# Hybrid stick-breaking attention and state-space layer with adaptive norm and projections

A Trainium2 kernel in Tile, and a series of changes to it. Each change is traced through the code, then its result is given.

The kernel normalises and modulates `x`, projects it with weights split into a rounded high part and a residual (three matmuls per product), and feeds two branches: a causal attention built from sigmoids and a running product, and a chunked state-space scan after a short convolution. Python generators for the branches are interleaved by `weave`, which always advances the part with the smallest share of its weight done, so the code order of the two streams is fixed when the kernel is traced. `out_ssm` projects the state-space half into `t2_d`, then the final loop projects the attention half, adds both, normalises and stores. Tiles share slots by tag: `sp` has eight `big`, four `bc`, three `v` and three `be`, two `at`, and one `th`, while PSUM banks come from `pj` (three), `pz`, `pt` and `pv`. The framework derives all semaphores; the one-column marker copies serve to set when a tile takes its slot.

## The inputs

The reference program's inputs, by name, type and shape:

~~~text
x: float32 [1, 1024, 1024]
c: float32 [1, 1024]
w_ada: float32 [1, 1024, 3072]
b_ada: float32 [1, 3072]
norm_in_gain: float32 [1, 1024]
w_in: float32 [1, 1024, 6672]
conv_w: float32 [1, 4, 1536]
conv_b: float32 [1, 1536]
dt_bias: float32 [1, 16]
a_log: float32 [1, 16]
d_skip: float32 [1, 16]
sb_norm_gain: float32 [1, 1024]
ssm_norm_gain: float32 [1, 1024]
w_out: float32 [1, 2048, 1024]
norm_f_gain: float32 [1024]
~~~

## The kernel

This version passes the check below.

~~~python
from contextlib import ExitStack
import concourse.bass as bass
import concourse.tile as tile
from concourse import mybir
from concourse.masks import make_identity
from concourse._compat import with_exitstack
F32 = mybir.dt.float32
F32R = mybir.dt.float32r
AF = mybir.ActivationFunctionType
ALU = mybir.AluOpType
AX = mybir.AxisListType
P = 128
S = 1024
D = 1024
KT = 8
TB = 8
HALF = 512
DP = 6672
EPS = 1e-6
C_Q, C_K, C_V, C_Z, C_XBC, C_DT, C_ZS = 0, 1024, 2048, 3072, 4096, 5632, 5648
@with_exitstack
def hybrid_layer_kernel(
    ctx: ExitStack,
    tc: tile.TileContext,
    x: bass.AP,
    c: bass.AP,
    w_ada: bass.AP,
    b_ada: bass.AP,
    norm_in_gain: bass.AP,
    w_in: bass.AP,
    conv_w: bass.AP,
    conv_b: bass.AP,
    dt_bias: bass.AP,
    a_log: bass.AP,
    d_skip: bass.AP,
    sb_norm_gain: bass.AP,
    ssm_norm_gain: bass.AP,
    w_out: bass.AP,
    norm_f_gain: bass.AP,
    out: bass.AP,
):
    nc = tc.nc
    V, A, G, T, SP = nc.vector, nc.scalar, nc.gpsimd, nc.tensor, nc.sync
    cp = ctx.enter_context(tc.tile_pool(name="cp", bufs=1))
    hp = ctx.enter_context(tc.tile_pool(name="hp", bufs=1))
    wp = ctx.enter_context(tc.tile_pool(name="wp", bufs=2))
    sp = ctx.enter_context(tc.tile_pool(name="sp", bufs=2))
    dr = ctx.enter_context(tc.tile_pool(name="dr", bufs=1, space=bass.MemoryType.DRAM))
    pj = ctx.enter_context(tc.tile_pool(name="pj", bufs=3, space=bass.MemoryType.PSUM))
    pz = ctx.enter_context(tc.tile_pool(name="pz", bufs=2, space=bass.MemoryType.PSUM))
    pt = ctx.enter_context(tc.tile_pool(name="pt", bufs=2, space=bass.MemoryType.PSUM))
    pv = ctx.enter_context(tc.tile_pool(name="pv", bufs=1, space=bass.MemoryType.PSUM))
    uid = [0]
    def mk(pool, tag, shape, dtype=F32, bufs=None):
        uid[0] += 1
        kw = {} if bufs is None else {"bufs": bufs}
        return pool.tile(shape, dtype, tag=tag, name=f"{tag}_{uid[0]}", **kw)
    def const(name, shape, dtype=F32):
        return cp.tile(shape, dtype, tag=name, name=name)
    def big(dtype=F32):
        return mk(sp, "big", [P, S], dtype, bufs=8)
    def bank(pool, tag):
        return mk(pool, tag, [P, HALF])
    rows = mk(sp, "cbm", [P, 2, P], bufs=2)[:, 0, :]
    SP.dma_start(rows[0:8, :], c.rearrange("o (k p) -> (o k) p", p=P))
    SP.dma_start(rows[8:24, :], b_ada[:, 0:2048].rearrange("o (k p) -> (o k) p", p=P))
    SP.dma_start(rows[24:32, :], norm_in_gain.rearrange("o (k p) -> (o k) p", p=P))
    ident = const("ident", [P, P])
    make_identity(nc, ident)
    ones = const("ones", [P, P])
    G.memset(ones, 1.0)
    eps_t = const("eps_t", [P, 2])
    G.memset(eps_t[:, 0:1], EPS)
    G.memset(eps_t[:, 1:2], 4.0 * EPS)
    pr = bank(pv, "pv")
    T.transpose(pr[:, :32], rows[0:32, :], ident[0:32, 0:32])
    cols = const("cols", [P, P])
    V.tensor_copy(cols[:, 0:32], pr[:, :32])
    cact = const("cact", [P, 8])
    A.activation(cact, cols[:, 0:8], AF.Tanh, scale=0.5)
    V.scalar_tensor_tensor(cact, cact, 1.0, cols[:, 0:8], op0=ALU.add, op1=ALU.mult)
    V.tensor_scalar_mul(cact, cact, 0.5)
    def late_consts():
        tri = const("tri", [P, P])
        G.affine_select(out=tri, in_=ones, compare_op=ALU.is_ge, fill=0.0, base=0,
                        pattern=[[1, P]], channel_multiplier=-1)
        tmp4 = mk(sp, "st", [P, 4, P], bufs=2)
        trigt = tmp4[:, 0, :]
        G.affine_select(out=trigt, in_=ones, compare_op=ALU.is_gt, fill=0.0, base=0,
                        pattern=[[-1, P]], channel_multiplier=1)
        rowb = tmp4[:, 1, :]
        G.dma_start(rowb[0:48, :], conv_w.rearrange("o t (k p) -> (o t k) p", p=P))
        G.dma_start(rowb[48:60, :], conv_b.rearrange("o (k p) -> (o k) p", p=P))
        G.dma_start(rowb[60:68, :], sb_norm_gain.rearrange("o (k p) -> (o k) p", p=P))
        G.dma_start(rowb[68:76, :], ssm_norm_gain.rearrange("o (k p) -> (o k) p", p=P))
        dsk = const("dsk", [8, 2])
        G.dma_start(dsk, d_skip.rearrange("o (k e) -> (o k) e", e=2))
        dtb = const("dtb", [P, 16])
        G.dma_start(dtb, dt_bias.broadcast_to([P, 16]))
        alog = const("alog", [P, 16])
        G.dma_start(alog, a_log.broadcast_to([P, 16]))
        dsk_rows = tmp4[0:8, 2, :]
        V.tensor_copy(dsk_rows.rearrange("k (e r) -> k e r", e=2),
                      dsk.unsqueeze(2).broadcast_to([8, 2, 64]))
        pr = bank(pv, "pv")
        T.transpose(pr[:, :76], rowb[0:76, :], ident[0:76, 0:76])
        V.tensor_copy(cols[:, 32:108], pr[:, :76])
        pr = bank(pv, "pv")
        T.transpose(pr[:, :8], dsk_rows, ident[0:8, 0:8])
        dcol = const("dcol", [P, 8])
        V.tensor_copy(dcol, pr[:, :8])
        cw = const("cw", [P, 60])
        V.tensor_scalar_mul(cw, cols[:, 32:92], 0.5)
        aneg = const("aneg", [P, 16])
        A.activation(aneg, alog, AF.Exp)
        V.tensor_scalar_mul(aneg, aneg, -1.0)
        return tri, trigt, tmp4[:, 3, :], dtb, dcol, cw, aneg
    def run(gen):
        for _ in gen:
            pass
    def chain(*gens):
        for g_ in gens:
            yield from g_
    def weave(*parts, until_first=False):
        live = [[g_, tot, 0.0] for g_, tot in parts]
        head = live[0]
        while live if not until_first else head in live:
            it = min(live, key=lambda z: z[2] / z[1])
            try:
                it[2] += next(it[0])
            except StopIteration:
                live.remove(it)
    h_hi, h_lo = [None] * KT, [None] * KT
    def split_w(raw, hi_ap, lo_ap):
        A.copy(hi_ap, raw)
        G.tensor_tensor(lo_ap, raw, hi_ap.bitcast(F32), op=ALU.subtract)
    def wtile(dtype, tag):
        return mk(wp, tag, [P, S], dtype)
    last_w = [None]
    def load_f(col):
        raw = wtile(F32, "raw")
        last_w[0] = SP.dma_start(raw[:, :KT * P].rearrange("p (k f) -> p k f", f=P),
                                 w_in[0][:, col:col + P].rearrange("(k p) f -> p k f", p=P))
        return raw
    def split_f(raw):
        n = KT * P
        whi, wlo = wtile(F32R, "whi"), wtile(F32R, "wlo")
        split_w(raw[:, :n], whi[:, :n], wlo[:, :n])
        return whi, wlo
    def mm_f(ps, whi, wlo, k):
        ws = slice(k * P, (k + 1) * P)
        for n, (w, h) in enumerate(((whi, h_hi[k]), (whi, h_lo[k]), (wlo, h_hi[k]))):
            for b in range(2):
                T.matmul(ps[b], w[:, ws], h[:, b * HALF:(b + 1) * HALF],
                         start=(k == 0 and n == 0), stop=(k == KT - 1 and n == 2))
    def inproj_f(col, res):
        whi, wlo = split_f(load_f(col))
        ps = [bank(pj, "pj"), bank(pj, "pj")]
        for k in range(KT):
            mm_f(ps, whi, wlo, k)
            yield 1.3
        res.append(ps)
    def inproj_v(vc, with_dt, v_tiles, dt_raw):
        n = 272 if with_dt else 256
        wts = {}
        for k0, k1 in (((0, 3), (3, 6), (6, 8)) if with_dt else ((0, 4), (4, 8))):
            nk = k1 - k0
            if k0 < 6:
                raw, whi, wlo = wtile(F32, "raw"), wtile(F32R, "whi"), wtile(F32R, "wlo")
            else:
                raw, whi, wlo = big(), big(F32R), big(F32R)
            rv = raw[:, :nk * n].rearrange("p (k f) -> p k f", f=n)
            rs = slice(k0 * P, k1 * P)
            SP.dma_start(rv[:, :, :256], w_in[0][rs, C_V + vc * 256:C_V + (vc + 1) * 256]
                         .rearrange("(k p) f -> p k f", p=P))
            if with_dt:
                SP.dma_start(rv[:, :, 256:272], w_in[0][rs, C_DT:C_DT + 16]
                             .rearrange("(k p) f -> p k f", p=P))
            split_w(raw[:, :nk * n], whi[:, :nk * n], wlo[:, :nk * n])
            for k in range(k0, k1):
                wts[k] = (whi, wlo, slice((k - k0) * n, (k - k0 + 1) * n))
        for i in range(TB):
            ps = bank(pj, "pj")
            ts_ = slice(i * P, (i + 1) * P)
            for k in range(KT):
                whi, wlo, ws = wts[k]
                T.matmul(ps[:, :n], h_hi[k][:, ts_], whi[:, ws], start=(k == 0), stop=False)
                T.matmul(ps[:, :n], h_hi[k][:, ts_], wlo[:, ws], start=False, stop=False)
                T.matmul(ps[:, :n], h_lo[k][:, ts_], whi[:, ws], start=False, stop=(k == KT - 1))
            for j in range(2):
                A.copy(v_tiles[j][:, i * P:(i + 1) * P], ps[:, j * P:(j + 1) * P])
            if with_dt:
                V.tensor_tensor(dt_raw[:, i, :], ps[:, 256:272], dtb, op=ALU.add)
            yield 2.6
    def v_alloc():
        return [mk(sp, "v", [P, S], bufs=3) for _ in range(2)]
    xt = []
    ssq = const("ssq", [P, TB])
    rstd = const("rstd", [P, TB])
    for i in range(TB):
        t = big()
        SP.dma_start(t, x[0, i * P:(i + 1) * P, :])
        xt.append(t)
    def aw_tile(k, s):
        n = 2 * k + s
        if n < 8:
            tag = f"h{'hl'[s]}{7 - k}"
            return hp.tile([P, KT, P], F32, tag=tag, name=f"aw{n}")
        tag, bufs = (("bc", 4), ("v", 3), ("bc", 4), ("v", 3), ("bc", 4), ("v", 3), ("bc", 4), ("be", 3))[n - 8]
        return mk(sp, tag, [P, KT, P], bufs=bufs)
    aws = []
    first = []
    for k in range(KT):
        pair = []
        for s in range(2):
            aw = aw_tile(k, s)
            SP.dma_start(aw, w_ada[0][:, s * D + k * P:s * D + (k + 1) * P]
                         .rearrange("(k p) f -> p k f", p=P))
            pair.append(aw)
        aws.append(pair)
        if k < 2:
            first.append(load_f(C_XBC + (10 if k == 0 else 8) * P))
    for i in range(TB):
        junk = mk(sp, "om", [P, 1028], bufs=2)
        A.activation(junk[:, :S], xt[i], AF.Square, accum_out=ssq[:, i:i + 1])
        A.activation(rstd[:, i:i + 1], ssq[:, i:i + 1], AF.Sqrt, scale=1.0 / D, bias=eps_t[:, 0:1])
        V.reciprocal(rstd[:, i:i + 1], rstd[:, i:i + 1])
        V.tensor_scalar_mul(xt[i], xt[i], rstd[:, i:i + 1])
    shc = const("shc", [P, 8])
    gsc = const("gsc", [P, 8])
    for n in range(2):
        whi, wlo = mk(sp, "sq", [P, S], F32R, bufs=2), mk(sp, "be", [P, S], F32R, bufs=3)
        split_w(first[n], whi, wlo)
        first[n] = (whi, wlo)
    ps_c = [bank(pj, "pj"), bank(pj, "pj")]
    ps_b = [bank(pj, "pj"), bank(pz, "pz")]
    def modulate(k):
        pa = bank(pv, "pv")
        for kk in range(KT):
            T.matmul(pa[:, 1:2], aws[k][1][:, kk, :], cact[:, kk:kk + 1],
                     start=(kk == 0), stop=(kk == KT - 1))
        acc = mk(sp, "cd", [P, P], bufs=2)
        V.tensor_scalar_mul(acc, aws[k][0][:, 0, :], cact[:, 0:1])
        for kk in range(1, KT):
            V.scalar_tensor_tensor(acc, aws[k][0][:, kk, :], cact[:, kk:kk + 1], acc,
                                   op0=ALU.mult, op1=ALU.add)
        T.matmul(pa[:, 0:1], acc, ones[:, 0:1], start=True, stop=True)
        V.tensor_tensor(shc[:, k:k + 1], pa[:, 0:1], cols[:, 8 + k:9 + k], op=ALU.add)
        V.tensor_tensor(gsc[:, k:k + 1], pa[:, 1:2], cols[:, 16 + k:17 + k], op=ALU.add)
        V.tensor_scalar(gsc[:, k:k + 1], gsc[:, k:k + 1], 1.0, cols[:, 24 + k:25 + k],
                        op0=ALU.add, op1=ALU.mult)
        hh = hp.tile([P, S], F32R, tag=f"hh{k}", name=f"hh{k}")
        hl = hp.tile([P, S], F32R, tag=f"hl{k}", name=f"hl{k}")
        hf = mk(sp, "at", [P, S], bufs=2)
        for hb in range(2):
            ptt = bank(pt, "pt")
            for q in range(4):
                i = hb * 4 + q
                T.transpose(ptt[:, q * P:(q + 1) * P], xt[i][:, k * P:(k + 1) * P], ident)
            sl = slice(hb * HALF, (hb + 1) * HALF)
            A.activation(hf[:, sl], ptt, AF.Identity, scale=gsc[:, k:k + 1], bias=shc[:, k:k + 1])
        V.tensor_copy(hh, hf)
        V.tensor_tensor(hl[:, :HALF], hf[:, :HALF], hh[:, :HALF].bitcast(F32), op=ALU.subtract)
        G.tensor_tensor(hl[:, HALF:], hf[:, HALF:], hh[:, HALF:].bitcast(F32), op=ALU.subtract)
        h_hi[k], h_lo[k] = hh, hl
    modulate(0)
    for k in range(KT):
        if k + 1 < KT:
            modulate(k + 1)
        mm_f(ps_c, *first[0], k)
        mm_f(ps_b, *first[1], k)
    tri, trigt, acT, dtb, dcol, cw, aneg = late_consts()
    def conv_post(j, ps, dst):
        u = mk(sp, "om", [P, 1028], bufs=2)
        G.memset(u[:, 0:3], 0.0)
        for b in range(2):
            A.copy(u[:, 3 + b * HALF:3 + (b + 1) * HALF], ps[b])
        V.tensor_scalar(dst, u[:, 3:3 + S], cw[:, 36 + j:37 + j], cw[:, 48 + j:49 + j],
                        op0=ALU.mult, op1=ALU.add)
        for tap in range(2, -1, -1):
            V.scalar_tensor_tensor(dst, u[:, tap:tap + S], cw[:, 12 * tap + j:12 * tap + j + 1],
                                   dst, op0=ALU.mult, op1=ALU.add)
        th = mk(sp, "th", [P, S], bufs=1)
        A.activation(th, dst, AF.Tanh)
        V.scalar_tensor_tensor(dst, th, 1.0, dst, op0=ALU.add, op1=ALU.mult)
    def conv_tile(j, dst):
        res = []
        yield from inproj_f(C_XBC + j * P, res)
        conv_post(j, res[0], dst)
    u_d = dr.tile([KT, P, S], F32, tag="u_d", name="u_d")
    y_d = dr.tile([KT, P, S], F32, tag="y_d", name="y_d")
    sq_s = mk(sp, "sq", [P, S], bufs=2)
    xs = [None] * 8
    Cg, Bg = [None, None], [None, None]
    Cg[0] = mk(sp, "bc", [P, S], bufs=4)
    Bg[0] = mk(sp, "bc", [P, S], bufs=4)
    conv_post(10, ps_c, Cg[0])
    conv_post(8, ps_b, Bg[0])
    v_cur = v_alloc()
    tmp3 = mk(sp, "st", [P, 4, P], bufs=2)
    dt_raw = tmp3[:, 3, :].rearrange("p (i h) -> p i h", h=16)
    run(inproj_v(0, True, v_cur, dt_raw))
    def xs_tiles(js):
        for j in js:
            xs[j] = big()
            yield from conv_tile(j, xs[j])
    def bc_tiles(g):
        Cg[g] = mk(sp, "bc", [P, S], bufs=4)
        yield from conv_tile(10 + g, Cg[g])
        Bg[g] = mk(sp, "bc", [P, S], bufs=4)
        yield from conv_tile(8 + g, Bg[g])
    dt_f = dt_raw.rearrange("p i h -> p (i h)")
    ex = tmp3[:, 0, :]
    V.scalar_tensor_tensor(ex, dt_f, -1.0, dt_f, op0=ALU.mult, op1=ALU.min)
    A.activation(ex, ex, AF.Exp)
    den = tmp3[:, 1, :]
    V.tensor_scalar_add(den, ex, 2.0)
    V.reciprocal(den, den)
    V.tensor_tensor(ex, ex, den, op=ALU.mult)
    usq = den
    V.tensor_tensor(usq, ex, ex, op=ALU.mult)
    ser = tmp3[:, 2, :]
    NT = 10
    V.tensor_scalar(ser, usq, 1.0 / (2 * NT + 1), 1.0 / (2 * NT - 1), op0=ALU.mult, op1=ALU.add)
    for n in range(NT - 2, -1, -1):
        V.tensor_tensor(ser, ser, usq, op=ALU.mult)
        V.tensor_scalar_add(ser, ser, 1.0 / (2 * n + 1))
    V.tensor_tensor(ser, ser, ex, op=ALU.mult)
    dt_t = const("dt_t", [P, TB, 16])
    dt_tf = dt_t.rearrange("p i h -> p (i h)")
    V.tensor_scalar(dt_tf, dt_f, 0.0, None, op0=ALU.max)
    V.scalar_tensor_tensor(dt_tf, ser, 2.0, dt_tf, op0=ALU.mult, op1=ALU.add)
    ld = tmp3[:, 1, :].rearrange("p (i h) -> p i h", h=16)
    ldf = ld.rearrange("p i h -> p (i h)")
    V.tensor_tensor(ld, dt_t, aneg.unsqueeze(1).broadcast_to([P, TB, 16]), op=ALU.mult)
    pr = bank(pt, "pt")
    T.matmul(pr[:, 0:P], tri, ldf, start=True, stop=True)
    T.matmul(pr[:, P:2 * P], trigt, ldf, start=True, stop=True)
    T.matmul(pr[:, 2 * P:3 * P], ldf, tri, start=True, stop=True)
    acum = const("acum", [P, TB, 16])
    V.tensor_copy(acum.rearrange("p i h -> p (i h)"), pr[:, 0:P])
    dte = const("dte", [P, TB, 16])
    A.activation(dte.rearrange("p i h -> p (i h)"), pr[:, P:2 * P], AF.Exp)
    V.tensor_copy(acT, pr[:, 2 * P:3 * P])
    acT_d = dr.tile([P, P], F32, tag="acT_d", name="acT_d")
    A.dma_start(acT_d, acT)
    run(xs_tiles(range(0, 4)))
    def ssd_group(g):
        Ct, Bt = Cg[g], Bg[g]
        st = None
        hs = slice(8 * g, 8 * g + 8)
        for ch in range(TB):
            ts_ = slice(ch * P, (ch + 1) * P)
            abc = mk(sp, "be", [P, 8, P], bufs=3)
            r0 = ch * 16 + 8 * g
            A.dma_start(abc, acT_d[r0:r0 + 8, :].unsqueeze(0).broadcast_to([P, 8, P]))
            m = mk(sp, "at", [P, 8, P], bufs=2)
            for h in range(8):
                V.tensor_scalar(m[:, h, :], abc[:, h, :], acum[:, ch, 8 * g + h:8 * g + h + 1], 0.0,
                                op0=ALU.subtract, op1=ALU.min)
            A.activation(m, m, AF.Exp)
            A.activation(abc, abc, AF.Exp)
            cd = mk(sp, "cdy", [P, 8], bufs=2)
            V.tensor_copy(cd, abc[:, :, P - 1])
            pc = bank(pt, "pt")
            T.matmul(pc[:, 0:P], Bt[:, ts_], Ct[:, ts_], start=True, stop=True)
            T.transpose(pc[:, P:2 * P], Bt[:, ts_], ident)
            cbm = mk(sp, "cbm", [P, 2, P], bufs=2)
            V.tensor_tensor(cbm[:, 0, :], pc[:, 0:P], tri, op=ALU.mult)
            V.tensor_copy(cbm[:, 1, :], pc[:, P:2 * P])
            V.tensor_tensor(m, m, cbm[:, 0:1, :].broadcast_to([P, 8, P]), op=ALU.mult)
            px = bank(pt, "pt")
            for j in range(4):
                T.transpose(px[:, j * P:(j + 1) * P], xs[4 * g + j][:, ts_], ident)
            xd = mk(sp, "yo", [P, 2, 8, 64], bufs=2)
            V.tensor_tensor(xd[:, 0], px.rearrange("p (h r) -> p h r", r=64),
                            dt_t[:, ch, hs].unsqueeze(2).broadcast_to([P, 8, 64]), op=ALU.mult)
            py = bank(pz, "pz")
            if ch > 0:
                G.tensor_tensor(abc, abc, Ct[:, ts_].unsqueeze(1).broadcast_to([P, 8, P]), op=ALU.mult)
            for j in range(4):
                for e in range(2):
                    h = 2 * j + e
                    po = py[64 * e:64 * e + 64, j * P:(j + 1) * P]
                    T.matmul(po, xd[:, 0, h, :], m[:, h, :], start=True, stop=(ch == 0))
                if ch > 0:
                    for e in range(2):
                        h = 2 * j + e
                        po = py[64 * e:64 * e + 64, j * P:(j + 1) * P]
                        T.matmul(po, st[:, h, :], abc[:, h, :], start=False, stop=True)
            for j in range(4):
                jj = 4 * g + j
                V.scalar_tensor_tensor(xs[jj][:, ts_], xs[jj][:, ts_], dcol[:, jj:jj + 1],
                                       py[:, j * P:(j + 1) * P], op0=ALU.mult, op1=ALU.add)
            if ch < TB - 1:
                G.tensor_tensor(xd[:, 1], xd[:, 0],
                                dte[:, ch, hs].unsqueeze(2).broadcast_to([P, 8, 64]), op=ALU.mult)
                pst = bank(pv, "pv")
                T.matmul(pst, cbm[:, 1, :], xd[:, 1].rearrange("p h r -> p (h r)"), start=True, stop=True)
                nst = mk(sp, "st", [P, 8, 64], bufs=2)
                psv = pst.rearrange("p (h r) -> p h r", r=64)
                if ch == 0:
                    V.tensor_copy(nst, psv)
                else:
                    V.tensor_tensor(nst, st, cd.unsqueeze(2).broadcast_to([P, 8, 64]), op=ALU.mult)
                    V.tensor_tensor(nst, nst, psv, op=ALU.add)
                st = nst
            yield 3.4
    def gate_ssm(j):
        res = []
        yield from inproj_f(C_ZS + j * P, res)
        ps = res[0]
        th = mk(sp, "th", [P, S], bufs=1)
        for b in range(2):
            sl = slice(b * HALF, (b + 1) * HALF)
            A.activation(th[:, sl], ps[b], AF.Tanh, scale=0.5)
            V.scalar_tensor_tensor(th[:, sl], th[:, sl], 1.0, ps[b], op0=ALU.add, op1=ALU.mult)
        V.tensor_tensor(xs[j], xs[j], th, op=ALU.mult)
        SP.dma_start(u_d[j], xs[j])
        if j == 0:
            A.activation(sq_s, xs[j], AF.Square)
        else:
            sq = mk(sp, "om", [P, 1028], bufs=2)
            A.activation(sq[:, :S], xs[j], AF.Square)
            G.tensor_tensor(sq_s, sq_s, sq[:, :S], op=ALU.add)
    def row_rstd(sq, eps_i, name):
        pr_ = bank(pt, "pt")
        for i in range(TB):
            T.matmul(pr_[:, i:i + 1], sq[:, i * P:(i + 1) * P], ones[:, 0:1], start=True, stop=True)
        r = const(name, [P, TB])
        A.activation(r, pr_[:, 0:TB], AF.Sqrt, scale=1.0 / D, bias=eps_t[:, eps_i:eps_i + 1])
        V.reciprocal(r, r)
        return r
    sq_a_box = []
    def chunks(w):
        if w <= 512:
            return [(0, max(w, 256))]
        if w == 640:
            return [(0, 384), (384, 256)]
        return [(0, 512), (512, w - 512)] if w != 768 else [(0, 512), (512, 256)]
    def qk(p, box):
        qs, k1 = [None, None], [None, None]
        res = []
        yield from inproj_f(C_Q + p * P, res)
        ps = res.pop()
        for e in range(2):
            qs[e] = big(F32R)
        for b in range(2):
            sl = slice(b * HALF, (b + 1) * HALF)
            for e in range(2):
                lo, hi = 64 * e, 64 * e + 64
                ol, oh = 64 * (1 - e), 64 * (1 - e) + 64
                A.copy(qs[e][lo:hi, sl], ps[b][lo:hi, :])
                V.tensor_tensor(qs[e][ol:oh, sl], ps[b][lo:hi, :], qs[e][lo:hi, sl].bitcast(F32),
                                op=ALU.subtract)
        yield from inproj_f(C_K + p * P, res)
        ps = res.pop()
        k2 = mk(sp, "bc", [P, S], F32R, bufs=4)
        for e in range(2):
            k1[e] = big(F32R)
        for b in range(2):
            sl = slice(b * HALF, (b + 1) * HALF)
            for e in range(2):
                lo, hi = 64 * e, 64 * e + 64
                ol, oh = 64 * (1 - e), 64 * (1 - e) + 64
                A.copy(k1[e][lo:hi, sl], ps[b][lo:hi, :])
                V.tensor_copy(k1[e][ol:oh, sl], ps[b][lo:hi, :])
                V.tensor_tensor(k2[lo:hi, sl], ps[b][lo:hi, :], k1[e][lo:hi, sl].bitcast(F32),
                                op=ALU.subtract)
        box[p] = (qs, k1, k2)
    zgs = {}
    def zgate(p):
        res = []
        yield from inproj_f(C_Z + p * P, res)
        ps = res.pop()
        zg = mk(sp, "bc", [P, S], bufs=4)
        for b in range(2):
            sl = slice(b * HALF, (b + 1) * HALF)
            A.activation(zg[:, sl], ps[b], AF.Tanh, scale=0.5)
            V.scalar_tensor_tensor(zg[:, sl], zg[:, sl], 1.0, ps[b], op0=ALU.add, op1=ALU.mult)
        V.tensor_scalar(zg, zg, cols[:, 92 + p:93 + p], 0.5, op0=ALU.mult, op1=ALU.mult)
        zgs[p] = zg
    def attn_block(pav, qs, k1, k2, v_t, i, q):
        W = (i + 1) * P
        ats = []
        for e in range(2):
            lo, hi = 64 * e, 64 * e + 64
            be = mk(sp, "be", [P, S], bufs=3)
            om = mk(sp, "om", [P, 1028], bufs=2)
            G.memset(om[:, W:W + 1], 1.0)
            for (c0, cw_) in chunks(W):
                pzt = bank(pz, "pz")
                T.matmul(pzt[:, :cw_], qs[e][:, i * P:(i + 1) * P], k1[e][:, c0:c0 + cw_],
                         start=True, stop=False)
                T.matmul(pzt[:, :cw_], qs[e][lo:hi, i * P:(i + 1) * P], k2[lo:hi, c0:c0 + cw_],
                         start=False, stop=True)
                use = min(cw_, W - c0)
                A.activation(be[:, c0:c0 + use], pzt[:, :use], AF.Sigmoid, scale=0.125)
                A.activation(om[:, c0:c0 + use], pzt[:, :use], AF.Sigmoid, scale=-0.125)
            G.affine_select(out=be[:, W - P:W], in_=be[:, W - P:W], compare_op=ALU.is_gt,
                            fill=0.0, base=0, pattern=[[-1, P]], channel_multiplier=1)
            G.affine_select(out=om[:, W - P:W], in_=om[:, W - P:W], compare_op=ALU.is_gt,
                            fill=1.0, base=0, pattern=[[-1, P]], channel_multiplier=1)
            omr = om[:, 0:W][:, ::-1]
            V.tensor_tensor_scan(omr, omr, omr, 1.0, op0=ALU.mult, op1=ALU.bypass)
            V.tensor_tensor(be[:, :W], be[:, :W], om[:, 1:W + 1], op=ALU.mult)
            at = mk(sp, "at", [P, S], bufs=2)
            for j0 in range(0, i + 1, 4):
                j1 = min(i + 1, j0 + 4)
                ptt = bank(pt, "pt")
                for j in range(j0, j1):
                    T.transpose(ptt[:, (j - j0) * P:(j - j0 + 1) * P], be[:, j * P:(j + 1) * P], ident)
                if e == 0:
                    A.copy(at[:, j0 * P:j1 * P], ptt[:, :(j1 - j0) * P])
                else:
                    V.tensor_copy(at[:, j0 * P:j1 * P], ptt[:, :(j1 - j0) * P])
            ats.append(at)
            yield 0.35 * (i + 1)
        for j in range(i + 1):
            for e in range(2):
                T.matmul(pav[64 * e:64 * e + 64, q * P:(q + 1) * P],
                         v_t[:, j * P + 64 * e:j * P + 64 * e + 64],
                         ats[e][:, j * P:(j + 1) * P], start=(j == 0), stop=(j == i))
        yield 0.001
    def attn(p, box, v_t, late=False):
        qs, k1, k2 = box.pop(p)
        yo = mk(sp, "yo", [P, S], bufs=2)
        if p == 0:
            sq_a_box.append(mk(sp, "sq", [P, S], bufs=2))
        sq_a = sq_a_box[0]
        for hb in (1, 0):
            pav = bank(pv, "pv")
            for q in (3, 2, 1, 0):
                yield from attn_block(pav, qs, k1, k2, v_t, 4 * hb + q, q)
            sl = slice(hb * HALF, (hb + 1) * HALF)
            if p == 0:
                A.activation(sq_a[:, sl], pav, AF.Square)
            else:
                sq = mk(sp, "th", [P, S], bufs=1)
                A.activation(sq[:, sl], pav, AF.Square)
                G.tensor_tensor(sq_a[:, sl], sq_a[:, sl], sq[:, sl], op=ALU.add)
            if late:
                A.copy(yo[:, sl], pav)
            else:
                V.tensor_tensor(yo[:, sl], pav, zgs[p][:, sl], op=ALU.mult)
        if late:
            yos[p] = yo
        else:
            SP.dma_start(y_d[p], yo)
    yos = {}
    def gate_late(p):
        yield from zgate(p)
        V.tensor_tensor(yos[p], yos[p], zgs[p], op=ALU.mult)
        SP.dma_start(y_d[p], yos[p])
    row = {}
    def gate_row():
        gate_b = mk(sp, "sq", [P, S], bufs=2)
        for k in range(KT):
            gw = wtile(F32, "raw")
            SP.dma_start(gw[:, :D], w_ada[0][k * P:(k + 1) * P, 2048:3072])
            if k == 0:
                V.tensor_scalar_mul(gate_b, gw[:, :D], cact[:, 0:1])
            else:
                V.scalar_tensor_tensor(gate_b, gw[:, :D], cact[:, k:k + 1], gate_b,
                                       op0=ALU.mult, op1=ALU.add)
            yield 0.3
        gw = wtile(F32, "raw")
        SP.dma_start(gw[0:1, :D], b_ada[:, 2048:3072])
        V.tensor_tensor(gate_b[0:1, :], gate_b[0:1, :], gw[0:1, :D], op=ALU.add)
        for b in range(2):
            sl = slice(b * HALF, (b + 1) * HALF)
            pg = bank(pj, "pj")
            T.matmul(pg, ones, gate_b[:, sl], start=True, stop=True)
            V.tensor_copy(gate_b[:, sl], pg)
        yield 1.7
        row["gate"] = gate_b
    def load_wout(base, hi_t, lo_t, tags=("raw",)):
        for k in range(KT):
            raw = wtile(F32, tags[k % len(tags)])
            SP.dma_start(raw[:, :D], w_out[0][base + k * P:base + (k + 1) * P, :])
            A.copy(hi_t[k], raw[:, :D])
            (G if k % 2 else V).tensor_tensor(lo_t[k], raw[:, :D], hi_t[k].bitcast(F32), op=ALU.subtract)
    def load_y(src, i, gain):
        if gain is not None and i < 3:
            yr = mk(sp, "big", [P, KT, P], bufs=8)
        else:
            yr = mk(sp, "bc", [P, KT, P], bufs=4)
        V.tensor_copy(yr[:, 0, 0:1], marks[0 if gain is not None else 6])
        SP.dma_start(yr, src[:, :, i * P:(i + 1) * P].rearrange("k p t -> p k t"))
        if gain is not None:
            G.tensor_tensor(yr, yr, cols[:, gain:gain + 8].unsqueeze(2).broadcast_to([P, KT, P]), op=ALU.mult)
        yh = wtile(F32R, "whi")[:, :S]
        yl = wtile(F32R, "wlo")[:, :S]
        yf = yr.rearrange("p k t -> p (k t)")
        A.copy(yh, yf)
        V.tensor_tensor(yl, yf, yh.bitcast(F32), op=ALU.subtract)
        return yh, yl
    def outproj(yh, yl, w_h, w_l, res):
        ps = [bank(pj, "pj"), bank(pj, "pj")]
        for k in range(KT):
            ks = slice(k * P, (k + 1) * P)
            for n, (y, w) in enumerate(((yh, w_h[k]), (yh, w_l[k]), (yl, w_h[k]))):
                for b in range(2):
                    T.matmul(ps[b], y[:, ks], w[:, b * HALF:(b + 1) * HALF],
                             start=(k == 0 and n == 0), stop=(k == KT - 1 and n == 2))
            yield 1.3
        res.append(ps)
    t2_d = dr.tile([TB, P, D], F32, tag="t2_d", name="t2_d")
    marks = {n: const(f"mark{n}", [P, 1]) for n in (0, 2, 6)}
    def out_ssm():
        V.tensor_copy(marks[0], zgs[7][:, 0:1])
        wo_h = [hp.tile([P, S], F32R, tag=f"hh{k}", name=f"woh{k}") for k in range(KT)]
        wo_l = [hp.tile([P, S], F32R, tag=f"hl{k}", name=f"wol{k}") for k in range(KT)]
        with tc.issue_after(last_w[0].ins):
            load_wout(1024, wo_h, wo_l, ("raw", "whi", "wlo"))
        for i in range(TB):
            with tc.issue_after(last_w[0].ins):
                yh, yl = load_y(u_d, i, 100)
            res = []
            yield from outproj(yh, yl, wo_h, wo_l, res)
            ps = res[0]
            t2 = big() if i < 3 else mk(sp, "bc", [P, S], bufs=4)
            V.tensor_copy(t2[:, 0:1], marks[0])
            with tc.issue_after(last_w[0].ins):
                SP.dma_start(t2, x[0, i * P:(i + 1) * P, :])
            t3 = mk(sp, "th", [P, S], bufs=1)
            for b in range(2):
                sl = slice(b * HALF, (b + 1) * HALF)
                V.scalar_tensor_tensor(t3[:, sl], ps[b], r_s[:, i:i + 1], row["gate"][:, sl],
                                       op0=ALU.mult, op1=ALU.mult)
            if i in (2, 6):
                V.tensor_copy(marks[i], t3[:, 0:1])
                row[i] = True
            G.tensor_tensor(t2, t2, t3, op=ALU.add)
            SP.dma_start(t2_d[i], t2)
    weave((ssd_group(0), 27.0), (chain(bc_tiles(1), xs_tiles(range(4, 8))), 62.0))
    box = {}
    weave((ssd_group(1), 27.0), (chain(*[gate_ssm(j) for j in range(4)], qk(0, box)), 63.0))
    weave((attn(0, box, v_cur[0]), 25.0),
          (chain(zgate(0), *[gate_ssm(j) for j in range(4, 8)], qk(1, box)), 73.0))
    r_s = row_rstd(sq_s, 1, "r_s")
    for p in range(1, 7):
        v_here = v_cur[p % 2]
        parts, tot = ([zgate(p)], 31.0) if p < 6 else ([], 21.0)
        if p % 2 == 1:
            v_cur = v_alloc()
            parts.append(inproj_v((p + 1) // 2, False, v_cur, None))
            tot += 21.0
        if p == 2:
            parts.append(gate_row())
            tot += 4.0
        parts.append(qk(p + 1, box))
        weave((attn(p, box, v_here, p == 6), 25.0), (chain(*parts), tot))
    tail = chain(gate_late(6), zgate(7), out_ssm())
    weave((attn(7, box, v_cur[1]), 55.0), (tail, 104.0), until_first=True)
    while 2 not in row:
        next(tail)
    r_a = row_rstd(sq_a_box[0], 0, "r_a")
    gf_b = mk(sp, "v", [P, S], bufs=3)
    SP.dma_start(gf_b, norm_f_gain.unsqueeze(0).broadcast_to([P, D]))
    slots = [("big", 8)] * 8 + [("v", 3)] * 2 + [("be", 3)] * 3 + [("at", 2)] * 2 + [("sq", 2)]
    wa = [mk(sp, t_, [P, S], F32R, bufs=n_) for t_, n_ in slots]
    for w_ in wa:
        V.tensor_copy(w_[:, 0:1], r_a[:, 0:1])
        V.tensor_copy(w_[:, 1:2], marks[2])
    wa_h, wa_l = wa[0::2], wa[1::2]
    with tc.issue_after(last_w[0].ins):
        load_wout(0, wa_h, wa_l)
    run(tail)
    fs = const("fs", [P, TB])
    for i in range(TB):
        yh, yl = load_y(y_d, i, None)
        res = []
        run(outproj(yh, yl, wa_h, wa_l, res))
        ps = res[0]
        t2 = mk(sp, "om", [P, 1028], bufs=2)[:, :S]
        V.tensor_copy(t2[:, 0:1], r_a[:, i:i + 1])
        SP.dma_start(t2, t2_d[i])
        r = mk(sp, "yo", [P, S], bufs=2)
        for b in range(2):
            sl = slice(b * HALF, (b + 1) * HALF)
            V.scalar_tensor_tensor(r[:, sl], ps[b], r_a[:, i:i + 1], row["gate"][:, sl],
                                   op0=ALU.mult, op1=ALU.mult)
        V.tensor_tensor(r, r, t2, op=ALU.add)
        sq = mk(sp, "th", [P, S], bufs=1)
        A.activation(sq, r, AF.Square, accum_out=fs[:, i:i + 1])
        A.activation(fs[:, i:i + 1], fs[:, i:i + 1], AF.Sqrt, scale=1.0 / D, bias=eps_t[:, 0:1])
        V.reciprocal(fs[:, i:i + 1], fs[:, i:i + 1])
        V.scalar_tensor_tensor(r, r, fs[:, i:i + 1], gf_b, op0=ALU.mult, op1=ALU.mult)
        SP.dma_start(out[0, i * P:(i + 1) * P, :], r)
_INS = ["x", "c", "w_ada", "b_ada", "norm_in_gain", "w_in", "conv_w", "conv_b", "dt_bias", "a_log",
        "d_skip", "sb_norm_gain", "ssm_norm_gain", "w_out", "norm_f_gain"]
_OUTS = [((1, S, D), "float32")]
def kernel(**inputs):
    import numpy as _np
    import concourse.bacc as _bacc
    import concourse.tile as _tile
    from concourse import mybir as _mybir
    from concourse.bass_utils import run_bass_kernel_spmd as _run
    nc = _bacc.Bacc("TRN2", target_bir_lowering=False, num_devices=1)
    arrays, args = {}, []
    for name in _INS:
        a = _np.ascontiguousarray(inputs[name])
        arrays[f"in_{name}_dram"] = a
        args.append(nc.dram_tensor(f"in_{name}_dram", a.shape, _mybir.dt.from_np(a.dtype), kind="ExternalInput").ap())
    for i, (shape, dtype) in enumerate(_OUTS):
        dt = _mybir.dt.from_np(_np.dtype(dtype))
        args.append(nc.dram_tensor(f"out_{i}_dram", shape, dt, kind="ExternalOutput").ap())
    with _tile.TileContext(nc, schedule_with_timeline_sim=True) as tc:
        hybrid_layer_kernel(tc, *args)
    r = _run(nc, [arrays], core_ids=[0])
    got = tuple(r.results[0][f"out_{i}_dram"] for i in range(len(_OUTS)))
    return got[0]
~~~

## The check

Each version is built for the chip and then run in the instruction-level simulator with its race detector on. The run must end, and the outputs must be finite and agree with the reference within bounds. A version can fail by a data race (a PSUM bank conflict among them), a semaphore race, a deadlock, NaN or inf, wrong values, a read of memory that it has not written, or a refusal by the build. The simulator fills memory that was never written with NaN and refuses most reads of bytes that still belong to an earlier tile. Tile gives a tile its slot at its first write; tiles of one tag take their slots in the order in which the code first writes them, while other ready work may be reordered; a deadlock over slots is found when the kernel is built.

## Change 1, to the kernel above

~~~diff
--- before.py
+++ after.py
@@ -660,9 +660,8 @@
     SP.dma_start(gf_b, norm_f_gain.unsqueeze(0).broadcast_to([P, D]))
     slots = [("big", 8)] * 8 + [("v", 3)] * 2 + [("be", 3)] * 3 + [("at", 2)] * 2 + [("sq", 2)]
     wa = [mk(sp, t_, [P, S], F32R, bufs=n_) for t_, n_ in slots]
-    for w_ in wa:
-        V.tensor_copy(w_[:, 0:1], r_a[:, 0:1])
-        V.tensor_copy(w_[:, 1:2], marks[2])
+    for w_ in wa[10:]:
+        V.tensor_copy(w_[:, 0:2], r_a[:, 0:2])
     wa_h, wa_l = wa[0::2], wa[1::2]
     with tc.issue_after(last_w[0].ins):
         load_wout(0, wa_h, wa_l)
~~~

The change removes the early marker writes from the ten `big` and `v` tiles of `wa`, and marks the other six with one two-column copy of `r_a`, so `marks[2]` is no longer read. Two things are to be checked: whether the ten unmarked tiles can take their slots at their first writes in `load_wout`, and whether the marked columns of `wa[10:]` are overwritten with weights before `outproj` reads them.

The loop `while 2 not in row` still drives `tail` past `i = 2`, so the six `big` tiles of `out_ssm` (three `yr`, three `t2`) are first written before `load_wout(0, wa_h, wa_l)` writes `wa[0]` to `wa[7]`. Each `yr` ends at its split into `yh` and `yl`, each `t2` at its DMA to `t2_d[i]`, and `qs` and `k1` end with `attn(7)`; none of them waits for `wa`. From `i = 3` on, `yr` and `t2` use `bc`, so the eight `big` slots have no later claimant. The three `v` slots go to `gf_b`, `wa[8]` and `wa[9]` as the earlier `v` tiles have their last reads. All ten first writes get slots.

`wa[10]` to `wa[15]` are the high and low tiles for `k = 5, 6, 7`. `A.copy(hi_t[k], raw[:, :D])` and the subtraction into `lo_t[k]` each write all 1024 columns, including 0 and 1. The overlap orders them after the marker and before the matmuls, so `outproj` reads only weights.

Verdict: it passes the check.

Result: the version passed the check.

## Change 2, on top of change 1

~~~diff
--- before.py
+++ after.py
@@ -585,7 +585,7 @@
             yr = mk(sp, "big", [P, KT, P], bufs=8)
         else:
             yr = mk(sp, "bc", [P, KT, P], bufs=4)
-        V.tensor_copy(yr[:, 0, 0:1], marks[0 if gain is not None else 6])
+        V.tensor_copy(yr[:, 0, 0:1], mark)
         SP.dma_start(yr, src[:, :, i * P:(i + 1) * P].rearrange("k p t -> p k t"))
         if gain is not None:
             G.tensor_tensor(yr, yr, cols[:, gain:gain + 8].unsqueeze(2).broadcast_to([P, KT, P]), op=ALU.mult)
@@ -606,9 +606,9 @@
             yield 1.3
         res.append(ps)
     t2_d = dr.tile([TB, P, D], F32, tag="t2_d", name="t2_d")
-    marks = {n: const(f"mark{n}", [P, 1]) for n in (0, 2, 6)}
+    mark = const("mark", [P, 1])
     def out_ssm():
-        V.tensor_copy(marks[0], zgs[7][:, 0:1])
+        V.tensor_copy(mark, zgs[7][:, 0:1])
         wo_h = [hp.tile([P, S], F32R, tag=f"hh{k}", name=f"woh{k}") for k in range(KT)]
         wo_l = [hp.tile([P, S], F32R, tag=f"hl{k}", name=f"wol{k}") for k in range(KT)]
         with tc.issue_after(last_w[0].ins):
@@ -620,7 +620,7 @@
             yield from outproj(yh, yl, wo_h, wo_l, res)
             ps = res[0]
             t2 = big() if i < 3 else mk(sp, "bc", [P, S], bufs=4)
-            V.tensor_copy(t2[:, 0:1], marks[0])
+            V.tensor_copy(t2[:, 0:1], mark)
             with tc.issue_after(last_w[0].ins):
                 SP.dma_start(t2, x[0, i * P:(i + 1) * P, :])
             t3 = mk(sp, "th", [P, S], bufs=1)
@@ -628,9 +628,6 @@
                 sl = slice(b * HALF, (b + 1) * HALF)
                 V.scalar_tensor_tensor(t3[:, sl], ps[b], r_s[:, i:i + 1], row["gate"][:, sl],
                                        op0=ALU.mult, op1=ALU.mult)
-            if i in (2, 6):
-                V.tensor_copy(marks[i], t3[:, 0:1])
-                row[i] = True
             G.tensor_tensor(t2, t2, t3, op=ALU.add)
             SP.dma_start(t2_d[i], t2)
     weave((ssd_group(0), 27.0), (chain(bc_tiles(1), xs_tiles(range(4, 8))), 62.0))
@@ -653,14 +650,12 @@
         weave((attn(p, box, v_here, p == 6), 25.0), (chain(*parts), tot))
     tail = chain(gate_late(6), zgate(7), out_ssm())
     weave((attn(7, box, v_cur[1]), 55.0), (tail, 104.0), until_first=True)
-    while 2 not in row:
-        next(tail)
     r_a = row_rstd(sq_a_box[0], 0, "r_a")
     gf_b = mk(sp, "v", [P, S], bufs=3)
     SP.dma_start(gf_b, norm_f_gain.unsqueeze(0).broadcast_to([P, D]))
     slots = [("big", 8)] * 8 + [("v", 3)] * 2 + [("be", 3)] * 3 + [("at", 2)] * 2 + [("sq", 2)]
     wa = [mk(sp, t_, [P, S], F32R, bufs=n_) for t_, n_ in slots]
-    for w_ in wa[10:]:
+    for w_ in wa:
         V.tensor_copy(w_[:, 0:2], r_a[:, 0:2])
     wa_h, wa_l = wa[0::2], wa[1::2]
     with tc.issue_after(last_w[0].ins):
~~~

The change replaces `marks` with one `mark` written at the start of `out_ssm`, removes the loop that advances `tail`, and marks all sixteen `wa` tiles from `r_a`. Two things are to be checked: whether the `bc` tiles of `load_y(y_d, ...)` get slots in an order that lets the final loop proceed, and whether the `big` tiles `out_ssm` requests after `wa` can get slots.

The `bc` tag has four slots. Its claimants still to come are, in code order, `yr` and `t2` of `out_ssm` for `i = 3` to `7` inside `run(tail)`, then the eight `yr` of `load_y(y_d, i, None)`. Each `yr` is freed by its split into `yh` and `yl`, each `t2` by its DMA to `t2_d[i]`. This order has no circle of its own; it needs `run(tail)` to advance.

`attn(7)` ends at 25.208 of weight 55.0, so `tail` has made 37 steps of 1.3: 16 in two `zgate` calls, then 8, 8 and 5 in `out_ssm`. The `t2 = big()` of `i = 2` thus comes after the sixteen markers, and `wa[0]` to `wa[7]` hold 8 of 8 `big` slots until the final loop's last `outproj`. Without `t2`, the add of `t3` stalls and the one `th` slot stays taken. `i = 3` cannot empty its two `pj` banks, and `i = 4` gets only the third. The final loop's banks queue behind these, so `wa` is never released: a deadlock.

Verdict: it deadlocks.

Result: the version deadlocked.

~~~text
DeadlockException: Deadlock detected!
Tile big_1488_9573 (needed by I-9574, InstTensorCopy from kernel.py::623) is waiting for a slot of tag 'big' of pool 'sp' (bufs=8); all of that tag's slots are held by big_1464_9491, big_1465_9492, big_1466_9493, big_1467_9494, big_1468_9495, big_1469_9496, big_1470_9497, big_1471_9498.
Tile om_1546_10109 (needed by I-10110, InstTensorCopy from kernel.py::671) is waiting for a slot of tag 'om' of pool 'sp' (bufs=2); all of that tag's slots are held by om_1530_9969, om_1538_10039.
Tile pj_1501_9656 (needed by I-9658, InstMatmult from kernel.py::604) is waiting for a slot of tag 'pj' of pool 'pj' (bufs=3); all of that tag's slots are held by pj_1493_9589, pj_1494_9590, pj_1500_9655.
[cut]
~~~

## Change 3, to the kernel above

~~~diff
--- before.py
+++ after.py
@@ -360,7 +360,7 @@
                                 op0=ALU.subtract, op1=ALU.min)
             A.activation(m, m, AF.Exp)
             A.activation(abc, abc, AF.Exp)
-            cd = mk(sp, "cdy", [P, 8], bufs=2)
+            cd = mk(sp, "cd", [P, P], bufs=2)[:, 0:8]
             V.tensor_copy(cd, abc[:, :, P - 1])
             pc = bank(pt, "pt")
             T.matmul(pc[:, 0:P], Bt[:, ts_], Ct[:, ts_], start=True, stop=True)
@@ -581,11 +581,7 @@
             A.copy(hi_t[k], raw[:, :D])
             (G if k % 2 else V).tensor_tensor(lo_t[k], raw[:, :D], hi_t[k].bitcast(F32), op=ALU.subtract)
     def load_y(src, i, gain):
-        if gain is not None and i < 3:
-            yr = mk(sp, "big", [P, KT, P], bufs=8)
-        else:
-            yr = mk(sp, "bc", [P, KT, P], bufs=4)
-        V.tensor_copy(yr[:, 0, 0:1], marks[0 if gain is not None else 6])
+        yr = mk(sp, "at", [P, KT, P], bufs=2) if gain is None else mk(sp, "big", [P, KT, P], bufs=8)
         SP.dma_start(yr, src[:, :, i * P:(i + 1) * P].rearrange("k p t -> p k t"))
         if gain is not None:
             G.tensor_tensor(yr, yr, cols[:, gain:gain + 8].unsqueeze(2).broadcast_to([P, KT, P]), op=ALU.mult)
~~~

The change puts `cd` in the `cd` tag, and makes `load_y` take `yr` from `big` for `u_d` and from `at` for `y_d`, without a marker write. Two things are to be checked: whether each `yr` of the final loop can get an `at` slot while `wa` is live, and whether each `yr` for `u_d` with `i >= 3` can get a `big` slot.

The `at` tag has two slots. `wa[13]` and `wa[14]` take both at their markers, and as the low tile for `k = 6` and the high tile for `k = 7` they are read by every `outproj` of the final loop. `load_y(y_d, i, None)` at `i = 0` then asks for a third `at` tile, first written by its DMA. It waits for `wa[13]` or `wa[14]`; these wait for the matmuls of `i = 7`; those need the `yr` of `i = 7`, which stands behind the `yr` of `i = 0` in the tag. With 2 of 2 slots held, the circle is closed.

`while 2 not in row` leaves `tail` at the first yield of `i = 3`, whose `yr` is already requested. The markers then give all eight `big` slots to `wa[0]` to `wa[7]`, and `run(tail)` asks for four more, for `i = 4` to `7`. The first of them waits for the same final matmuls, whose `yh` and `yl` stand behind its own in the `whi` and `wlo` tags. This second fault lies earlier in the code, but neither circle needs the other, so both stand in the deadlocked build.

Verdict: it deadlocks.

Result: the version deadlocked.

~~~text
DeadlockException: Deadlock detected!
Tile at_1525_9924 (needed by I-9925, InstDMACopy from kernel.py::585) is waiting for a slot of tag 'at' of pool 'sp' (bufs=2); all of that tag's slots are held by at_1484_9545, at_1485_9546.
Tile om_1546_10118 (needed by I-10119, InstTensorCopy from kernel.py::673) is waiting for a slot of tag 'om' of pool 'sp' (bufs=2); all of that tag's slots are held by om_1530_9980, om_1538_10049.
Tile big_1497_9662 (needed by I-9663, InstDMACopy from kernel.py::585) is waiting for a slot of tag 'big' of pool 'sp' (bufs=8); all of that tag's slots are held by big_1471_9532, big_1472_9533, big_1473_9534, big_1474_9535, big_1475_9536, big_1476_9537, big_1477_9538, big_1478_9539.
If the tiles on a line above must be live at the same time, raise bufs= for their tag or give some of them another tag.
[cut]
~~~

## Change 4, to the kernel above

~~~diff
--- before.py
+++ after.py
@@ -653,8 +653,6 @@
         weave((attn(p, box, v_here, p == 6), 25.0), (chain(*parts), tot))
     tail = chain(gate_late(6), zgate(7), out_ssm())
     weave((attn(7, box, v_cur[1]), 55.0), (tail, 104.0), until_first=True)
-    while 2 not in row:
-        next(tail)
     r_a = row_rstd(sq_a_box[0], 0, "r_a")
     gf_b = mk(sp, "v", [P, S], bufs=3)
     SP.dma_start(gf_b, norm_f_gain.unsqueeze(0).broadcast_to([P, D]))
~~~

The change removes the loop that advances `tail` until `row` holds 2, leaving the marker copies from `r_a` and `marks[2]` into `wa` directly after the last `weave`. Two things are to be checked: whether `marks[2]` has been written when the `wa` marker copies read it, and whether the `big` tiles that `out_ssm` requests in `run(tail)` can get slots beside those of `wa`.

`marks[2]` has one writer, `V.tensor_copy(marks[i], t3[:, 0:1])`, after the `outproj` of `i = 2`. `attn(7)` yields 25.208 of weight 55.0, so `tail` makes 37 steps of 1.3: 16 in two `zgate` calls, then 8, 8 and 5 in `out_ssm`. The writer is not reached, and `V.tensor_copy(w_[:, 1:2], marks[2])` reads an unwritten column. `load_wout` overwrites column 1, so no output depends on it, but the check counts a read of unwritten memory as a failure. That fault needs a run; slots are settled earlier, at build time.

The same count puts `t2 = big()` of `i = 2` after the markers, where `wa[0]` to `wa[7]` take 8 of 8 `big` slots until the final loop's last `outproj`. That `t2` waits, so `G.tensor_tensor(t2, t2, t3, op=ALU.add)` waits and `t3` keeps the one `th` slot. `i = 3` then holds two `pj` banks unread and `i = 4` gets the third, lacking its second. The final loop's banks come later in the tag, so its matmuls never free `wa`, and the build deadlocks.

Verdict: it deadlocks.

Result: the version deadlocked.

~~~text
DeadlockException: Deadlock detected!
Tile big_1488_9591 (needed by I-9592, InstTensorCopy from kernel.py::623) is waiting for a slot of tag 'big' of pool 'sp' (bufs=8); all of that tag's slots are held by big_1464_9493, big_1465_9494, big_1466_9495, big_1467_9496, big_1468_9497, big_1469_9498, big_1470_9499, big_1471_9500.
Tile om_1546_10129 (needed by I-10130, InstTensorCopy from kernel.py::675) is waiting for a slot of tag 'om' of pool 'sp' (bufs=2); all of that tag's slots are held by om_1530_9989, om_1538_10059.
Tile th_1496_9661 (needed by I-9662, InstTensorScalarPtr from kernel.py::629) is waiting for a slot of tag 'th' of pool 'sp' (bufs=1); all of that tag's slots are held by th_1489_9594.
[cut]
~~~
